# A change to a kernel

A Trainium2 kernel in Tile. Each change is traced through the code before it is run; then its result is given, and at the end why.

## The inputs

From the reference program:

~~~python
D_MODEL = 1024
BATCH = 1
SEQ = 512
DEPTH = 4
DEC_BATCH = 1
DEC_SEQ = 64
PAST_LEN = 128
CHUNK = 64
N_MIXERS = 3
N_RG = (DEPTH + 2) // 3
N_SWA = (DEPTH + 1) // 3
N_FOX = DEPTH // 3
D_FF = 4 * D_MODEL
HEAD_DIM = 64
N_HEADS = D_MODEL // HEAD_DIM
SWA_KV_HEADS = 4
SWA_GROUP = N_HEADS // SWA_KV_HEADS
WINDOW = 128
WIN_CHUNKS = WINDOW // CHUNK
FOX_Q_BLOCK = 128
LRU_WIDTH = D_MODEL
LRU_BLOCKS = 4
LRU_BLOCK_W = LRU_WIDTH // LRU_BLOCKS
CONV_WIDTH = 4
LRU_C = 8.0
N_BUCKETS = 32
MAX_DISTANCE = 128
ALPHA = (2.0 * DEPTH) ** 0.25
BETA = (8.0 * DEPTH) ** -0.25
LN_EPS = 1e-5
ATTN_SCALE = HEAD_DIM ** -0.5
kernel_name = "hybrid_streaming_encoder_step"
~~~

The reference program's inputs, by name, type and shape:

~~~text
x_prompt: float32 [1, 512, 1024]
x_sample: float32 [1, 64, 1024]
state_rg_conv: float32 [2, 1, 3, 1024]
state_rg_h: float32 [2, 1, 1024]
cache_swa_k: float32 [1, 1, 128, 4, 64]
cache_swa_v: float32 [1, 1, 128, 4, 64]
cache_fox_k: float32 [1, 1, 128, 16, 64]
cache_fox_v: float32 [1, 1, 128, 16, 64]
cache_fox_logf: float32 [1, 1, 128, 16]
ln_gain: float32 [4, 2, 1024]
ln_bias: float32 [4, 2, 1024]
ffn_w_up: float32 [4, 1024, 4096]
ffn_w_down: float32 [4, 4096, 1024]
rg_w_in: float32 [2, 1024, 2048]
rg_conv_w: float32 [2, 4, 1024]
rg_conv_b: float32 [2, 1024]
rg_gate_w: float32 [2, 4, 256, 512]
rg_gate_b: float32 [2, 4, 512]
rg_lambda: float32 [2, 1024]
rg_w_out: float32 [2, 1024, 1024]
swa_w_qkv: float32 [1, 1024, 1536]
swa_sinks: float32 [1, 16]
swa_w_out: float32 [1, 1024, 1024]
rel_bias_table: float32 [32, 16]
fox_w_in: float32 [1, 1024, 3088]
fox_b_f: float32 [1, 16]
fox_w_out: float32 [1, 1024, 1024]
~~~

## The kernel

This version passes the check below. Parts that the changes do not touch are left out, as marked.

~~~python
from contextlib import ExitStack
# ... lines 2 to 8 stand in the diff
ALU = mybir.AluOpType
PSUM = bass.MemoryType.PSUM
DRAM = bass.MemoryType.DRAM
P = 128
C = 8
TP = 512
TS = 64
T = TP + TS
NH = T // 2
RT = 580
SO = 515
SLOT = 584
# ... lines 21 to 26 left out
FREE = (AF.Copy, AF.Identity, AF.Square, AF.Relu)
# ... lines 28 to 30 left out
_n = 0
for _name, _w in (("lng", 64), ("lnb", 64), ("cw", 64), ("cb", 16), ("gbr", 16), ("gbi", 16),
                  ("lam", 16), ("h0", 16), ("cst", 48), ("sink", 24), ("bf", 16)):
    _cols[_name] = _n
    _n += _w
NPAR = _n
# ... lines 37 to 58 left out
SIDX = {n: i for i, n in enumerate(SLICES)}
class Load:
    RATE = {"vector": (1.4, 105), "scalar": (1.02, 110), "gpsimd": (2.5, 120)}
    LAT = 150.0
    def __init__(self):
        self.now = 0.0
        self.t = {n: 0.0 for n in self.RATE}
        self.dma = [0.0, 0.0, 0.0]
        self.written, self.used = {}, {}
        self.func = None
    def cost(self, name, n):
        a, b = self.RATE[name]
        return a * n + b
    def pick(self, n, *names):
        return min(names, key=lambda e: max(self.t[e], self.now) + self.cost(e, n))
    def region(self, x):
        s, ap = x.offset, x.ap
        if x.space != DRAM:
            s, ap = s % ap[0][0], ap[1:]
        runs = [(s, s + 1)]
        for d, n in reversed(ap):
            lo, hi = runs[0][0], runs[-1][1]
            if d == 0 or n == 1:
                continue
            if len(runs) == 1 and d <= hi - lo or n * len(runs) > 16:
                runs = [(lo, hi + d * (n - 1))]
            else:
                runs = [(p + d * i, q + d * i) for i in range(n) for p, q in runs]
        return x.tensor.name, runs
    def ready(self, *xs, by=None):
        t = 0.0
        for x in xs:
            k, runs = self.region(x)
            for lo, hi in runs:
                t = max([t] + [w + (e != by) * self.LAT for a, b, w, e in self.written.get(k, ()) if a < hi and lo < b])
        return t
    def account(self, outs, ins, t, e=None):
        for x in ins:
            k = x.tensor.name
            self.used[k] = max(self.used.get(k, 0.0), t)
        for x in outs:
            k, runs = self.region(x)
            w = self.written.get(k, [])
            for lo, hi in runs:
                w = [v for v in w if v[0] < lo or v[1] > hi]
            self.written[k] = w + [(lo, hi, t, e) for lo, hi in runs]
    def reuse(self, old, new):
# ... lines 106 to 121 stand in the diff
            else:
                c = load.cost(name, n) + (5.4 * n if op == "reciprocal" else 0.0) + 95.0 * (len(outs) - 1)
                if name == "scalar" and a[1] not in FREE and a[1] != load.func:
# ... lines 125 to 135 stand in the diff
        for x in out.shape:
            n *= x
        d[0] = max(d[0], load.ready(src, out)) + 60.0
# ... lines 139 to 151 stand in the diff
        self.at = self.out = None
class Net:
    def __init__(self, ctx, tc, a):
        self.tc, self.nc, self.a = tc, Core(tc.nc), a
# ... lines 156 to 163 stand in the diff
        self.tacc = 0.0
        self.pint, self.rot, self.nrot = PINT, ROT, 0
        self.ndma = self.nsplit = self.npe = 0
        self.pend, self.lows = [], []
        self.wst, self.wt, self.turns = {}, {}, {}
    def nm(self, n):
        self.uid += 1
        return f"{n}_{self.uid}"
    def slot(self, n, dt=F32, shape=None):
        return self.sb.tile(shape or [P, SLOT], dt, name=self.nm(n), tag="slot", bufs=self.nslot)
    def half(self, n, dt=F32):
        return self.sb.tile([P, NH + 4], dt, name=self.nm(n), tag="half", bufs=12)
    def tiny(self, n):
        return self.sb.tile([P, 8], F32, name=self.nm(n), tag="tiny", bufs=14)
    def psum(self, tag):
        old = self.turns.get(tag, [])[-2:]
        if len(old) == 2:
            for o in list(self.pend):
                if o.out is None and any(isinstance(x, bass.AP) and x.tensor.name == old[0].tensor.name for x in o.on):
                    self.force(o)
        return self.turn(self.ps.tile([P, 512], F32, name=self.nm(tag), tag=tag, bufs=2), tag, 2)
    def turn(self, t, tag, n):
        h = self.turns.setdefault(tag, [])
        self.load.reuse(h[-n] if len(h) >= n else None, t)
        h.append(t)
        return t
    def pmain(self):
        self.nrot += 1
        return self.psum(self.rot[self.nrot % len(self.rot)])
    paux = pmain
    def par(self, name, i=0, w=1):
# ... lines 195 to 201 stand in the diff
        t = self.turn(self.sb.tile([P, 1024], F32, name=self.nm("ws"), tag="ws", bufs=STG), "ws", STG)
        n = 1024 // parts
        for k in range(parts):
            self.nc.sync.dma_start(t[:, n * k:n * k + n], self.a["w"][self.todo[i]][:, n * k:n * k + n])
            if k < parts - 1:
                yield
        self.wst[i] = t
        self.ndma += 1
    def op(self, f, engines, n, on=(), due=0.0):
        o = Op(f, engines, n, on, due)
        self.pend.append(o)
        self.pend.sort(key=lambda o: o.due)
# ... lines 214 to 220 stand in the diff
                self.force(d)
        if o.out is None:
            self.emit(o)
    def since(self, o):
        if o.at is None:
            if any(isinstance(d, Op) and d.out is None for d in o.on):
                return None
            o.at = self.load.ready(*[x for d in o.on for x in (d.out if isinstance(d, Op) else (d,))])
        return o.at
    def react(self):
        ld = self.load
        while True:
            self.start_jobs()
            for o in self.pend:
                at = self.since(o)
                if at is None:
                    continue
                e = ld.pick(o.n, *o.engines)
                if ld.t[e] <= ld.now + self.horizon and at <= max(ld.t[e], ld.now) + self.slack:
                    self.emit(o)
# ... lines 241 to 245 left out
    def split_ops(self, i, k, f, on, due, engines=DP, read=None):
        e = {}
        def hi(eng):
# ... lines 249 to 251 left out
        def lo(eng):
            l = self.slot("wl", F32R)
            eng.tensor_tensor(l[:, :512], f(), e["h"][:, :512].bitcast(F32), op=ALU.subtract)
            self.wt.setdefault(i, {})[k] = (e["h"], l)
# ... lines 256 to 258 left out
        a = self.op(hi, ("scalar",), 512, on, due - 10)
        self.wops[i, k] = self.op(lo, engines, 512, [a], due)
# ... lines 261 to 266 left out
    def wsplit(self, i, k, engines=DP, due=0.0):
        self.readers.setdefault(i, 2)
        f = self.wst[i][:, 512 * k:512 * k + 512]
        self.split_ops(i, k, lambda: f, [f], due, engines, (i, 1))
    def wpair(self, i, k, due=0.0):
        self.readers.setdefault(i, 7)
        part = lambda n, q: self.wst[i + n][:, 512 * q:512 * q + 512]
        raw = self.sums.setdefault(i, {})
        def tt(n, x, y, op, due):
            on = [raw[v][0] if isinstance(v, int) else v for v in (x, y)]
            get = lambda v: raw[v][1]["t"][:, :512] if isinstance(v, int) else v
            e = {}
            def f(eng):
                e["t"] = self.slot("ss")
                eng.tensor_tensor(e["t"][:, :512], get(x), get(y), op=op)
                self.was_read(i, 2)
                return [e["t"][:, :512]]
            raw[n] = (self.op(f, self.DP, 512, on, due), e)
        if k == 5:
            tt(5, part(1, 0), part(1, 1), ALU.add, due - 30)
# ... lines 287 to 297 left out
    def plan(self):
        self.jobs, self.sums, i = [], {}, 0
        while i < len(self.todo):
            kind, l, m = SLICES[self.todo[i]]
# ... lines 302 to 307 left out
        self.jpos = {(i, k): n for n, (i, k, _) in enumerate(self.jobs)}
        self.njob = self.nused = 0
        self.wops, self.readers, self.dues = {}, {}, {}
    def load_more(self):
        while self.ndma < len(self.todo) and self.ndma < self.nsplit + STG:
            for _ in self.stage():
                pass
    def next_job(self):
        i, k, last = self.jobs[self.njob]
        assert last < self.ndma
        (self.wsplit if k < 2 and last == i else self.wpair)(i, k, due=self.due_of(self.njob))
        self.njob += 1
        return self.wops[i, k]
    def due_of(self, n):
        d = self.dues.get(self.jobs[n][:2])
        if d is None:
            d = self.npe + 24.0 * (n - self.nused)
        return d
    def start_jobs(self):
        self.load_more()
        while self.njob < len(self.jobs) and self.njob < self.nused + 2 * self.ring:
            i, k, last = self.jobs[self.njob]
            if last >= self.ndma or i >= self.cap:
                return
            self.next_job()
    def feed(self, upto=-1):
# ... lines 334 to 337 left out
        while True:
# ... lines 339 to 341 left out
            i, k, last = self.jobs[self.njob]
            if last >= self.ndma:
                assert self.njob > upto
                return
            if self.njob <= upto or i < self.cap and self.njob < self.nused + 2 * self.ring and (
                    self.njob < self.nused + 2 * self.near or self.njob < 24 or
                    n < 2 * self.burst and self.load.ready(self.wst[last]) <= self.load.now):
# ... lines 349 to 358 left out
    def piece(self, i, k):
        n = self.jpos[i, k]
        if self.reacting:
            while self.njob <= n:
                self.load_more()
                self.next_job()
            if self.wops[i, k].out is None:
                self.force(self.wops[i, k])
        elif k not in self.wt.get(i, ()):
            self.feed(n)
        return self.wt[i][k]
    def done(self, *names):
# ... lines 371 to 376 left out
    def task(self, g):
        self.bg.append(g)
    def later(self, f, *on):
        self.mid.append((self.load.ready(*on) + self.margin, f))
    margin = 100.0
    def pump(self, force=False):
        mid, self.mid = self.mid, []
        for t, f in mid:
            if force or t <= self.load.now:
                f()
            else:
                self.mid.append((t, f))
        for g in list(self.bg):
            try:
                next(g)
            except StopIteration:
                self.bg.remove(g)
    def drain(self, tasks=None):
        while any(g in self.bg for g in (tasks if tasks is not None else self.bg)):
            self.pump(True)
    def step(self, mms, n, evac, ps=None, start=True, stop=True, resume=False):
        nc = self.nc
        ps = self.pmain() if ps is None else ps
        last = len(mms) - 1
        for i, (l, r) in enumerate(mms):
            nc.tensor.matmul(ps[:, :n], l, r, start=start and i == 0, stop=stop and i == last, skip_group_check=resume)
# ... lines 403 to 414 left out
    def wmm(self, w, js, rhs):
        out = []
        for j, (rh, rl) in zip(js, rhs):
            hi, lo = (x[j // 4][:, (j % 4) * P:(j % 4) * P + P] for x in w)
# ... lines 419 to 484 left out
    def ln_task(self, half, idx, final=False):
# ... lines 486 to 554 left out
    def res_evac(self, m, first, last, lnidx, final=False):
# ... lines 556 to 577 left out
    def out_evac(self, half, m, first, last, lnidx, ps, final=False):
# ... lines 579 to 584 left out
    def out_step(self, half, name, m, pairs, rhs, first, last, lnidx, final=False):
# ... lines 586 to 610 left out
    def ffn(self, i, final=False):
# ... lines 612 to 617 left out
        for b in range(4):
# ... lines 619 to 652 left out
                def f(half, ps):
                    x = {}
                    def u():
                        if "u" not in x:
                            x["u"] = self.half("u")[:, :NH]
                        return x["u"]
                    square(m, half, u, [ps[:, :NH]], lambda: ps[:, :NH])
                    if half == 1:
                        self.ndown += 1
                        if b == 0 and self.ndown % 2 == 0:
                            self.ring = self.ring_ffn - self.ndown // 2 * (self.ring_ffn - self.ring_str) / 4
# ... lines 664 to 667 left out
            def sums(m, half, x, y, op):
                e = {}
                def add(eng):
                    e["u"] = self.half("u")[:, :NH]
                    eng.tensor_tensor(e["u"], x[:, :NH], y.out[0], op=op)
                    return [e["u"]]
                square(m, half, lambda: e["u"], [self.op(add, ("vector",), NH, [x[:, :NH], y], -1.0)])
            def unit(g):
# ... lines 676 to 683 left out
                def run(p):
                    hi, lo = self.piece(i0, p)
                    mms = []
                    for j, (rh, rl) in enumerate(rhs_of[p]()):
                        wh, wl = (t[:, j * P:j * P + P] for t in (hi, lo))
                        mms += [(wh, rh), (wh, rl), (wl, rh)]
                    n = bank[p]
                    if p in (1, 2, 4, 5):
                        x[n] = self.pmain()
                    elif p == 6:
                        self.force(x[1])
                    elif p == 7:
                        self.force(x[6])
                    elif p == 3:
                        self.force(x[5])
                    def copy(eng):
                        v = self.half("v")[:, :NH]
                        eng.activation(v, x[n][:, :NH], AF.Copy)
                        return [v]
                    def evac(_):
                        if p in (1, 5, 4, 6):
                            x[p] = self.op(copy, ("scalar",), NH, [x[n][:, :NH]], -2.0)
                        elif p == 2:
                            sums(2 * g, 0, x["w"], x[1], ALU.add)
                        elif p == 7:
                            sums(2 * g + 1, 1, x["z"], x[5], ALU.add)
                            sums(2 * g + 1, 0, x["z"], x[4], ALU.subtract)
                        elif p == 3:
                            sums(2 * g, 1, x["y"], x[6], ALU.add)
                    self.step(mms, NH, evac, x[n], p in (1, 2, 4, 5), True, p in (3, 6, 7))
                    self.used(i0, p)
# ... lines 715 to 734 left out
            last = None
            for g in range(4):
                run = unit(g)
# ... lines 738 to 746 left out
                last = run
# ... lines 748 to 763 left out
            if b < 3:
                order = [(1, 0), (1, 1)] + [(h, m) for m in range(2, 8) for h in (0, 1)]
            else:
                order = [(0, m) for m in range(2, 8)] + [(1, m) for m in range(8)]
# ... lines 768 to 775 left out
    def ffn_order(self, i):
# ... lines 777 to 780 left out
        for b in range(4):
# ... lines 782 to 791 left out
            seq = [(0, 1), (0, 2), (0, 5), (0, 4), (0, 6)]
# ... lines 793 to 815 left out
    def split_out(self, name, rhs, lnidx, second):
        def run(half, kh, j):
            for mm in range(2):
                self.out_step(half, name(kh, j), 2 * j + mm, [(4 * mm + c, 4 * kh + c) for c in range(4)], rhs,
                              kh == 0, kh == 1, lnidx)
            if half == 1:
                self.done(name(kh, j))
# ... lines 823 to 836 left out
    def rglru(self, l, lnidx):
# ... lines 838 to 840 left out
        def conv(m):
# ... lines 842 to 850 left out
            h, lo = self.slot("ch", F32R), self.slot("cl", F32R)
# ... lines 852 to 862 left out
            def f(half, ps):
                if half == 0:
                    up[m] = self.slot("up")
                    nc.gpsimd.memset(up[m][:, 0:3], 0.0)
                    nc.gpsimd.tensor_copy(up[m][:, SO:SO + 3], self.par("cst", (l * 8 + m) * 3, 3))
                    nc.gpsimd.memset(up[m][:, SO + 3 + TS:SLOT], 0.0)
                    nc.scalar.activation(up[m][:, 3:3 + NH], ps[:, :NH], AF.Copy)
                else:
                    k = TP - NH
                    copy(up[m][:, 3 + NH:3 + TP], ps[:, :k], k)
                    copy(up[m][:, SO + 3:SO + 3 + TS], ps[:, k:NH], TS)
                    self.task(conv(m))
# ... lines 875 to 921 left out
            def f(half, ps):
                if half == 0:
                    G[m] = self.slot("G")
                copy(G[m][:, half * NH:(half + 1) * NH], ps[:, :NH], NH)
                if half == 1:
                    G2.add(m)
# ... lines 928 to 939 left out
        def late():
# ... lines 941 to 974 left out
        ps = []
# ... lines 976 to 1004 left out
    def setup(self, nslot, todo=None):
        nc = self.nc
        self.nslot = nslot
        self.todo = list(range(len(SLICES))) if todo is None else todo
# ... lines 1009 to 1021 left out
        self.acc = [None, None]
# ... lines 1023 to 1035 left out
        for _ in range(9):
# ... lines 1037 to 1040 left out
        for _ in first:
# ... lines 1042 to 1044 left out
        for _ in range(2):
# ... lines 1046 to 1093 left out
class Net2(Net):
# ... lines 1095 to 1104 left out
    def _att(self):
        self.vready = False
        while self.att_on or self.units or self.flight:
            new = self.units.pop(0) if self.units and self.vready else None
            old = self.flight
            at = lambda n: [u for age, u in old if age == n]
            if new:
                new["qk"]()
            for u in at(2):
                self.transp(u)
            for u in at(3):
                u["av"]()
            for u in at(1):
                u["sc"]()
            if new:
                new["mx"]()
            for u in at(2):
                self.tevac(u)
            for u in at(3):
# ... lines 1124 to 1129 left out
    def att_finish(self):
        self.att_on = False
        while self.units or self.flight:
# ... lines 1133 to 1135 left out
    def qk3x(self, items, start=True, stop=True):
        nc = self.nc
        for i, (a, b) in enumerate(((0, 0), (0, 1), (1, 0))):
            for out, q, k in items:
# ... lines 1140 to 1142 left out
        def f(half, ps):
            if half == 0:
                store[m] = (self.slot("qh", F32R), self.slot("ql", F32R))
            s = slice(half * NH, (half + 1) * NH)
            qh, ql = store[m]
            nc.scalar.activation(qh[:, s], ps[:, :NH], AF.Copy, scale=0.125)
            nc.vector.scalar_tensor_tensor(ql[:, s], ps[:, :NH], 0.125, qh[:, s].bitcast(F32), op0=ALU.mult,
                                           op1=ALU.subtract)
        return f
    def q_sample(self, q):
        nc = self.nc
        qs = self.sb.tile([P, 2, P], F32R, name=self.nm("qs"), tag="qs", bufs=2)
# ... lines 1155 to 1160 left out
    def split2(self, hi, lo, src, eng):
        nc = self.nc
        nc.scalar.activation(hi, src, AF.Copy)
        eng.tensor_tensor(lo, src, hi.bitcast(F32), op=ALU.subtract)
# ... lines 1165 to 1172 left out
    def wait_o(self, ps):
        for p in ps:
            while p not in self.O:
                self.pump(True)
    def transp(self, u):
        u["t"] = [self.psum("t") for _ in range(2)]
# ... lines 1179 to 1198 left out
    def bias_setup(self):
# ... lines 1200 to 1204 left out
        for _ in range(16):
            yield
        ps = self.paux()
# ... lines 1208 to 1216 left out
    def swa(self, lnidx):
# ... lines 1218 to 1222 left out
        kc = self.slot("kc", shape=[P, 2, P])
        nc.sync.dma_start(kc, self.a["skc"])
        kcs = self.slot("kcs", F32R, shape=[P, 2, 2, P])
        self.split2(kcs[:, 0], kcs[:, 1], kc, nc.vector)
        ko = self.slot("ko", shape=[P, 2, 256])
# ... lines 1228 to 1232 left out
            def f(half, ps):
                if half == 0:
                    Kt[g] = (self.slot("kh", F32R), self.slot("kl", F32R))
                s = slice(half * NH, (half + 1) * NH)
                kh, kl = Kt[g]
                nc.scalar.activation(kh[:, s], ps[:, :NH], AF.Copy)
                nc.vector.tensor_tensor(kl[:, s], ps[:, :NH], kh[:, s].bitcast(F32), op=ALU.subtract)
                if half == 1:
                    nc.scalar.activation(ko[:, g, 0:P], ps[:, 384 - NH:TP - NH], AF.Copy)
                    nc.scalar.activation(ko[:, g, P + 64:256], ps[:, TP - NH:NH], AF.Copy)
                    if g == 1:
                        nc.sync.dma_start(self.a["swk"], ko)
            return f
        def bias_load(p):
            bt = self.slot("bt", shape=[P, 2, 256])
# ... lines 1248 to 1256 left out
        def bias_band(p):
            bt = B[p][0]
            nc.gpsimd.tensor_tensor(bt, bt, band[:, :256].unsqueeze(1).to_broadcast([P, 2, 256]), op=ALU.add)
        def pair(p):
# ... lines 1261 to 1264 left out
            def unit(d):
                regions = [(0, 2, 128, 0, 256), (256, 3, 256, 0, 256)] if d else [(128, 0, 0, 128, 128), (256, 1, 0, 0, 256)]
                u = {"n": (512, 512)}
                ops = [(2 * h + i, h, r[0], r[4], r[3]) for h in range(2) for i, r in enumerate(regions)]
                if d == 0:
                    ops += [(4, 0, 0, P, None), (5, 1, 0, P, None)]
                n = len(ops)
                def qk():
# ... lines 1273 to 1276 left out
                    u["s"] = [self.psum("s") for _ in range(2)]
                    for col, b, k0, _, w in regions:
# ... lines 1279 to 1281 left out
                        qq = [x["qs"][:, i] for i in range(2)]
                        self.qk3x([(u["s"][0][:, 0:P], qq, [kcs[:, i, g] for i in range(2)])])
                        self.qk3x([(u["s"][1][:, 0:P], qq, [k[i][:, TP - 64:T] for i in range(2)])])
                def mx():
                    bt, bs = B[p]
                    mx, nm, es, den = (self.tiny(x) for x in ("mx", "nm", "es", "den"))
                    u["nm"] = nm
                    pt = [self.slot("pt", shape=[P, 512]) for _ in range(2)]
                    u.update(pt=pt, es=es, den=den)
                    for i, h, c, w, bc in ops:
                        bb = bs[:, P * h:P * h + P] if bc is None else bt[:, h, bc:bc + w]
                        nc.vector.tensor_tensor_reduce(pt[h][:, c:c + w], u["s"][h][:, c:c + w], bb, 1.0, NEG,
                                                       ALU.add, ALU.max, mx[:, i:i + 1])
                    sk = nsk[:, 3 * p:3 * p + 2].unsqueeze(2).to_broadcast([P, 2, 2])
                    m4 = lambda t: t[:, 0:4].rearrange("p (h b) -> p h b", b=2)
                    nc.vector.scalar_tensor_tensor(m4(nm), m4(mx), -1.0, sk, op0=ALU.mult, op1=ALU.min)
                    nc.vector.tensor_tensor(m4(es), m4(nm), sk, op=ALU.subtract)
                    if d == 0:
                        sks = nsk[:, 3 * p + 2:3 * p + 3]
                        nc.vector.tensor_tensor(nm[:, 4:5], mx[:, 4:5], mx[:, 5:6], op=ALU.max)
                        nc.vector.scalar_tensor_tensor(nm[:, 4:5], nm[:, 4:5], -1.0, sks, op0=ALU.mult, op1=ALU.min)
                        nc.vector.tensor_tensor(es[:, 4:5], nm[:, 4:5], sks, op=ALU.subtract)
                def ex():
                    pt, nm, es, den = u["pt"], u["nm"], u["es"], u["den"]
                    for i, h, c, w, _ in ops:
                        o = pt[h][:, c:c + w]
                        nc.scalar.activation(o, o, AF.Exp, bias=nm[:, min(i, 4):min(i, 4) + 1], accum_out=den[:, i:i + 1])
                    ne = min(n, 5)
                    nc.scalar.activation(es[:, :ne], es[:, :ne], AF.Exp)
                def sc():
                    den, es = u["den"], u["es"]
                    ne = min(n, 5)
                    if d == 0:
                        nc.vector.tensor_tensor(den[:, 4:5], den[:, 4:5], den[:, 5:6], op=ALU.add)
                    nc.vector.tensor_tensor(den[:, :ne], den[:, :ne], es[:, :ne], op=ALU.add)
                    nc.vector.reciprocal(den[:, :ne], den[:, :ne])
                    for i, h, c, w, _ in ops:
                        self.scale(u, "p" if h else "v", h, c, w, min(i, 4))
                def av():
# ... lines 1321 to 1323 left out
                    for _, b, _, _, _ in regions:
                        js = [(1, 0)] if b == 0 else [(2 * (b % 2), b - 1), (2 * (b % 2) + 1, b)]
                        for i, (j, t) in enumerate(js):
# ... lines 1327 to 1335 left out
                u.update(qk=qk, mx=mx, ex=ex, sc=sc, av=av)
# ... lines 1337 to 1341 left out
        for m in range(8):
# ... lines 1343 to 1346 left out
            qi.append((("sq", 0, m), ev))
        vt = [self.slot("v", shape=[P, 2, 256]) for _ in range(3)]
# ... lines 1349 to 1365 left out
        for half in range(2):
# ... lines 1367 to 1375 left out
            else:
# ... lines 1377 to 1381 left out
                self.done(("sv", 0, 0), ("sv", 0, 1))
# ... lines 1383 to 1387 left out
    def fox(self, lnidx):
# ... lines 1389 to 1412 left out
        def fev(t, ps):
            nc.vector.tensor_tensor(zt[:, 16 * t:16 * t + 16], ps[:, 256:272], self.par("bf", 0, 16), op=ALU.add)
            if t == 4:
                self.task(ftask())
        def ftask():
# ... lines 1418 to 1425 left out
            for _ in self.log1p(a_, a_, t1_, t2_):
# ... lines 1427 to 1434 left out
            while not f:
# ... lines 1436 to 1439 left out
            sc = lambda o, d, i: nc.vector.tensor_tensor_scan(o, one[:16, :d.shape[1]], d, i, op0=ALU.mult, op1=ALU.add)
# ... lines 1441 to 1446 left out
            for src, c0, n in ((cc, 0, T), (cs, T, 256)):
                hi, lo = self.slot("fh", F32R), self.slot("fl", F32R)
                self.split2(hi[:16, :n], lo[:16, :n], src[:16, :n], nc.vector)
                nc.sync.dma_start(crow[:, 0, c0:c0 + n], hi[:16, :n].bitcast(F32))
                nc.sync.dma_start(crow[:, 1, c0:c0 + n], lo[:16, :n].bitcast(F32))
            prep(0)
            for _ in range(5):
# ... lines 1454 to 1458 left out
            def f(half, ps):
                if half == 0:
                    Kt[m] = (self.slot("kh", F32R), self.slot("kl", F32R))
                    kf[0] = self.slot("kf")
                s = slice(half * NH, (half + 1) * NH)
                kh, kl = Kt[m]
                nc.scalar.activation(kh[:, s], ps[:, :NH], AF.Copy)
                nc.vector.tensor_copy(kf[0][:, s], ps[:, :NH])
                nc.gpsimd.tensor_tensor(kl[:, s], kf[0][:, s], kh[:, s].bitcast(F32), op=ALU.subtract)
                if half == 1:
                    nc.sync.dma_start(self.a["fxk"][:, m, :], kf[0][:, :T])
            return f
        def cache(p):
            kc[p] = self.half("kc")
            nc.sync.dma_start(kc[p][:, :P], self.a["fkc"][:, p])
            VC[p] = self.sb.tile([P, P], F32, name=self.nm("vc"), tag="vc", bufs=3)
# ... lines 1475 to 1494 left out
        def pair(p):
            q, k = Q[p], Kt[p]
            x = {}
            def unit(blocks, sample):
# ... lines 1499 to 1503 left out
                ops = [(2 * i + h, h, r[1], r[2]) for i, r in enumerate(regs) for h in range(2)]
# ... lines 1505 to 1531 left out
                def mx():
# ... lines 1533 to 1538 left out
                def ex():
                    pt, nm, den = u["pt"], u["nm"], u["den"]
                    for i, h, c0, w in ops:
                        nc.scalar.activation(pt[h][:, c0:c0 + w], u["s"][h][:, c0:c0 + w], AF.Exp, bias=nm[:, i:i + 1],
                                             accum_out=den[:, i:i + 1])
# ... lines 1544 to 1572 left out
            def f(half, ps):
                self.q_evac(Q, m)(half, ps)
                if half == 1:
                    pair(m)
            return f
        def vproj(g, ts=range(5)):
            n = 2 if g else 4
            ws = [self.weight(("fv", g, j)) for j in range(n)]
            if ts[0] == 0:
                vt = [self.slot("v", shape=[P, 2, 256]) for _ in range(3)]
# ... lines 1583 to 1600 left out
            if t == 4:
                self.done(*(("fv", g, j) for j in range(n)))
# ... lines 1603 to 1625 left out
def _tiles(w, k0, nk, m0, nm):
    import numpy as np
# ... lines 1628 to 1631 left out
def pack(inp):
    import numpy as np
    g = {k: np.asarray(v) for k, v in inp.items()}
    cols = lambda heads, w: np.concatenate([np.arange(h * w, h * w + w) for h in heads])
    perm = cols(_pair_heads(), 64)
# ... lines 1637 to 1641 left out
    vf = np.zeros((1024, 512), fox.dtype)
# ... lines 1643 to 1645 left out
    W = np.empty((len(SLICES), P, 1024), fox.dtype)
    for i, (kind, l, m) in enumerate(SLICES):
# ... lines 1648 to 1675 left out
    fm = lambda x: np.ascontiguousarray(x.reshape(x.shape[0], C, P).transpose(2, 1, 0))
    chan = lambda v: np.ascontiguousarray(v.reshape(-1, C, P).transpose(2, 0, 1)).reshape(P, -1)
    x = np.concatenate([g["x_prompt"][0], g["x_sample"][0]], 0)
    prm = np.zeros((P, NPAR), x.dtype)
    def put(name, v):
        prm[:v.shape[0], _cols[name]:_cols[name] + v.shape[1]] = v
# ... lines 1682 to 1710 left out
    return {
        "w": W, "x": fm(x), "prm": prm, "ident": np.eye(P, dtype=np.float32), "band": band, "caus": caus,
# ... lines 1713 to 1719 left out
OUTS = {"y": (P, C, T), "rgc": (P, 2, C, 6), "rgh": (P, 2, C, 2), "swk": (P, 2, 256), "swv": (256, 256),
        "fxk": (P, C, T), "fxv": (T, 1024), "fxf": (16, T)}
def unpack(r):
    import numpy as np
    tok = lambda a: np.ascontiguousarray(a.transpose(2, 1, 0)).reshape(a.shape[2], C * P)
# ... lines 1725 to 1737 left out
def program(tc, a):
    with ExitStack() as ctx:
        ctx.enter_context(tc.manual_schedule())
        n = Net2(ctx, tc, a)
        n.setup(66)
        n.rglru(0, 0)
        n.task(n.bias_setup())
        n.ffn(0)
        n.swa(2)
        n.ffn(1)
        n.fox(4)
        n.ffn(2)
        n.rglru(1, 6)
# ... lines 1751 to 1756 stand in the diff
    from concourse.bass_utils import run_bass_kernel_spmd as _run
    nc = _bacc.Bacc("TRN2", target_bir_lowering=False, num_devices=1)
    arrays = pack(inputs)
    a = {n: nc.dram_tensor(n, v.shape, mybir.dt.from_np(v.dtype), kind="ExternalInput").ap() for n, v in arrays.items()}
    outs = {n: nc.dram_tensor("o_" + n, s, F32, kind="ExternalOutput").ap() for n, s in OUTS.items()}
    with _tile.TileContext(nc) as tc:
        program(tc, {**a, **outs})
    r = _run(nc, [arrays], core_ids=[0])
    return unpack({n: r.results[0]["o_" + n] for n in OUTS})
~~~

## The check

Each version is built for the chip and then run in the instruction-level simulator with its race detector on. The run must end, and the outputs must be finite and agree with the reference within bounds. A version can fail by a data race, a semaphore race, a deadlock, NaN or inf, wrong values, a read of memory that it has not written, or a refusal by the build. The simulator fills memory that was never written with NaN and refuses most reads of bytes that still belong to an earlier tile. Tile gives a tile its slot at its first write; tiles of one tag take their slots in the order in which the code first writes them, while other ready work may be reordered; a deadlock over slots is found when the kernel is built. The race detector takes semaphore waits and drains, with what follows from them, as order. Queue order serves between TensorE's matmuls and transposes, except in the row-tile case below; on another engine it does not order a compute instruction's write after an earlier compute instruction's read, whatever the distance. It also counts as data races, when nothing orders them, two engines on one PSUM bank and 32-partition quadrant, reads included; two matmuls from different row tiles of one tiling mode into one bank and quadrant; and two Pool instructions in which different Q7 cores both read or both write the same 16 partitions, the cores being counted from each operand's start partition. A wait on an engine's compute instruction covers its earlier compute instructions. Most reads of SBUF or PSUM bytes last written under another tensor's name are refused, padding included.

## Change 1, to the kernel above

~~~diff
--- before.py
+++ after.py
@@ -2,7 +2,7 @@
 import concourse.bass as bass
 import concourse.tile as tile
 from concourse import mybir
-from concourse._compat import with_exitstack
+from concourse.tensor_handle import PSumTensorHandle, SBTensorHandle
 F32 = mybir.dt.float32
 F32R = mybir.dt.float32r
 AF = mybir.ActivationFunctionType
@@ -106,16 +106,17 @@
         if old is not None:
             self.written[new.tensor.name] = [(0, 1 << 30, max(self.used.get(old.tensor.name, 0.0), self.ready(old)), None)]
 class Engine:
-    def __init__(self, nc, load, name):
-        self._e, self._l, self._n = getattr(nc, name), load, name
+    def __init__(self, core, *names):
+        self._c, self._l, self._names = core, core.load, names
     def __getattr__(self, op):
-        f, load, name = getattr(self._e, op), self._l, self._n
+        core, load, names = self._c, self._l, self._names
         def call(out, *a, **k):
             outs = [out] + [v for n, v in k.items() if n == "accum_out"]
             ins = [x for x in list(a) + [v for n, v in k.items() if n != "accum_out"] if isinstance(x, bass.AP)]
             n = 1
             for x in (ins[0] if op == "tensor_reduce" else out).shape[1:]:
                 n *= x
+            name = names[0] if len(names) == 1 else load.pick(n, *names)
             dep = load.ready(*ins, out, by=name)
             if name == "tensor":
                 end = load.now = max(load.now, dep) + n / 2.4 * (1 if a[0].dtype == F32R or op == "transpose" else 4) + 11.5
@@ -125,11 +126,11 @@
                     load.func, c = a[1], c + 1283.0
                 end = load.t[name] = max(load.t[name], dep) + c
             load.account(outs, ins, end, name)
-            return f(out, *a, **k)
+            core.plan.add([(e, op) for e in names], out, a, k, outs, ins, n)
         return call
 class Queue:
-    def __init__(self, nc, load):
-        self._e, self._l = nc.sync, load
+    def __init__(self, core):
+        self._c, self._l = core, core.load
     def dma_start(self, out, src):
         load, d = self._l, self._l.dma
         n = 4
@@ -139,13 +140,261 @@
         d[1] = max(d[0], d[1]) + 475.0
         d[2] = max(d[2], d[1] + 650.0) + n / 360.0
         load.account([out], [src], d[2] + 1000.0)
-        return self._e.dma_start(out, src)
+        self._c.plan.add([("sync", "dma_start")], out, (src,), {}, [out], [src], n)
 class Core:
     def __init__(self, nc):
-        self.load = Load()
+        self.load, self.plan = Load(), Plan(nc)
         for n in ("tensor", "vector", "scalar", "gpsimd"):
-            setattr(self, n, Engine(nc, self.load, n))
-        self.sync = Queue(nc, self.load)
+            setattr(self, n, Engine(self, n))
+        self.sync = Queue(self)
+    def any(self, *names):
+        return Engine(self, *names)
+class Tile:
+    def __init__(self, pool, shape, dt, name, tag, bufs):
+        self.pool, self.shape, self.dt, self.name, self.tag, self.bufs = pool, shape, dt, name, tag, bufs
+        self.real, self.ops, self.left, self.idx = None, [], 0, 0
+    def get(self):
+        if self.real is None:
+            self.real = self.pool.tile(self.shape, self.dt, name=self.name, tag=self.tag, bufs=self.bufs)
+        return self.real
+class Pool:
+    def __init__(self, pool, plan, handle):
+        self.pool, self.plan, self.handle = pool, plan, handle
+    def tile(self, shape, dt, name, tag, bufs):
+        self.plan.tile(Tile(self.pool, shape, dt, name, tag, bufs))
+        return self.handle(name=name, shape=shape, dtype=dt).ap()
+class Item:
+    __slots__ = ("alts", "out", "a", "k", "n", "pe", "pred", "succ", "tiles", "late", "at", "wait", "end", "seq", "func", "r32", "cols")
+class Plan:
+    LAT = {"tensor": 230.0, "vector": 110.0, "scalar": 110.0, "gpsimd": 130.0, "sync": 0.0}
+    AHEAD = 48
+    def __init__(self, nc):
+        self.nc, self.items, self.tiles, self.tags, self.acc = nc, [], {}, {}, {}
+    def tile(self, t):
+        self.tags.setdefault(t.tag, []).append(t)
+        self.tiles[t.name] = t
+    def region(self, x):
+        s, ap = x.offset, x.ap
+        p0, p1 = 0, 1
+        if x.space != DRAM:
+            p0 = s // ap[0][0]
+            p1 = p0 + ap[0][1]
+        return p0, p1, Load.region(None, x)[1]
+    def add(self, alts, out, a, k, outs, ins, n):
+        o = Item()
+        o.alts, o.out, o.a, o.k, o.n, o.seq = alts, out, a, k, n, len(self.items)
+        o.pe = alts[0][0] == "tensor"
+        o.pred, o.succ, o.tiles = set(), [], []
+        o.at = o.end = None
+        o.func = a[1] if alts[0][0] == "scalar" and a[1] not in FREE else None
+        o.r32 = o.pe and (a[0].dtype == F32R or alts[0][1] == "transpose")
+        o.cols = a[0].shape[-1] if o.pe else 0
+        rw = [(x, False) for x in ins] + [(x, True) for x in outs]
+        if o.pe and k.get("start") is False:
+            rw.append((out, False))
+        for x, w in rw:
+            name = x.tensor.name
+            t = self.tiles.get(name)
+            if t is not None and t not in o.tiles:
+                o.tiles.append(t)
+                t.ops.append(o)
+                t.left += 1
+            p0, p1, runs = self.region(x)
+            rec = self.acc.setdefault(name, [])
+            keep = []
+            for r in rec:
+                q0, q1, lo, hi, other, ow = r
+                if other is not o and (w or ow) and p0 < q1 and q0 < p1 and any(l < hi and lo < h for l, h in runs):
+                    o.pred.add(other)
+                    if w and p0 <= q0 and q1 <= p1 and any(l <= lo and hi <= h for l, h in runs):
+                        continue
+                keep.append(r)
+            self.acc[name] = keep + [(p0, p1, l, h, o, w) for l, h in runs]
+        self.items.append(o)
+    def cost(self, o, alt):
+        e, op = alt
+        n = o.n
+        if e == "tensor":
+            return max(n / 2.4 + 11.5, 110.0 if o.cols > 64 else 56.0) if o.r32 else max(4 * n / 2.4, 4 * 27.0) + 11.5
+        if e == "scalar":
+            return 1.02 * n + 110.0 + (95.0 if "accum_out" in o.k else 0.0)
+        if e == "gpsimd":
+            return 2.5 * n + 120.0 if op == "tensor_tensor" else 1.2 * n + 100.0
+        if e == "sync":
+            return 60.0
+        if op == "scalar_tensor_tensor":
+            return 1.85 * n + 90.0
+        return (6.8 if op == "reciprocal" else 1.35) * n + 100.0
+    def lat(self, p, o):
+        e, f = p.alts[0][0], o.alts[0][0]
+        return 0.0 if e == f == "tensor" else 40.0 if e == f else self.LAT[e]
+    def run(self):
+        items = self.items
+        for g, q in self.tags.items():
+            self.tags[g] = q = sorted((t for t in q if t.ops), key=lambda t: t.ops[0].seq)
+            for i, t in enumerate(q):
+                t.idx = i
+        for o in items:
+            o.wait = len(o.pred)
+            for p in o.pred:
+                p.succ.append(o)
+        extra = {}
+        for q in self.tags.values():
+            for t in q:
+                if t.idx >= t.bufs and t.ops:
+                    u = q[t.idx - t.bufs]
+                    for x in u.ops:
+                        if x.seq < t.ops[0].seq:
+                            extra.setdefault(x, []).append(t.ops[0])
+        clock = 0.0
+        nominal = {}
+        for o in items:
+            if o.pe:
+                nominal[o] = clock
+                clock += self.cost(o, o.alts[0])
+        for o in reversed(items):
+            c = min(self.cost(o, x) for x in o.alts)
+            if o.alts[0][0] == "sync":
+                c += 2600.0 + o.n / 360.0
+            late = nominal[o] if o.pe else clock + 20000.0 + 0.001 * o.seq
+            for x in o.succ + extra.get(o, []):
+                if not o.pe:
+                    late = min(late, x.late - self.lat(o, x) - c)
+            o.late = late
+        self.simulate()
+    def simulate(self):
+        import heapq
+        from bisect import bisect_left
+        names = ("tensor", "scalar", "vector", "gpsimd", "sync")
+        free = {n: 0.0 for n in names}
+        cand = {n: [] for n in names}
+        func = [None]
+        dma = [0.0, 0.0]
+        room = {g: q[0].bufs for g, q in self.tags.items()}
+        todo = {g: [t.idx for t in q] for g, q in self.tags.items()}
+        heap = [(0.0, 0, None)]
+        count = 1
+        pes = [o for o in self.items if o.pe]
+        head = 0
+        done = set()
+        def offer(o):
+            for e, _ in o.alts:
+                cand[e].append(o)
+        def gets(o):
+            for t in o.tiles:
+                if t.left > 0 and t.tag_free:
+                    g = todo[t.tag]
+                    if room[t.tag] < 1 + bisect_left(g, t.idx):
+                        return False
+            return True
+        for q in self.tags.values():
+            for t in q:
+                t.tag_free = True
+        for o in self.items:
+            o.at = 0.0
+            if not o.wait:
+                offer(o)
+        order = []
+        left = len(self.items)
+        while left:
+            now, _, rel = heapq.heappop(heap)
+            if rel is not None:
+                room[rel] += 1
+            while heap and heap[0][0] <= now:
+                _, _, rel = heapq.heappop(heap)
+                if rel is not None:
+                    room[rel] += 1
+            again = True
+            while again:
+                again = False
+                for e in names:
+                    if free[e] > now:
+                        continue
+                    best, key = None, None
+                    soon = None
+                    if e == "tensor":
+                        while head < len(pes) and pes[head].end is not None:
+                            head += 1
+                        last = pes[min(head + self.AHEAD, len(pes)) - 1].seq if head < len(pes) else -1
+                    for o in cand[e]:
+                        if e == "tensor" and o.seq > last:
+                            continue
+                        if o.at > now:
+                            soon = o.at if soon is None else min(soon, o.at)
+                            continue
+                        k = (o.late + (1500.0 if o.func and o.func != func[0] else 0.0), o.seq)
+                        if (key is None or k < key) and gets(o):
+                            best, key = o, k
+                    if best is None:
+                        if soon is not None:
+                            heapq.heappush(heap, (soon, count, None))
+                            count += 1
+                        continue
+                    o = best
+                    alt = next(x for x in o.alts if x[0] == e)
+                    c = self.cost(o, alt)
+                    if len(o.alts) > 1 and e == "gpsimd":
+                        v = max(free["vector"], now) + self.cost(o, o.alts[0])
+                        for x in cand["vector"]:
+                            if x is not o and x.at <= now and x.late <= o.late and gets(x):
+                                v += self.cost(x, x.alts[0])
+                        if v <= now + c:
+                            soon = max(free["vector"], now + 50.0)
+                            heapq.heappush(heap, (soon, count, None))
+                            count += 1
+                            continue
+                    if o.func and o.func != func[0]:
+                        func[0] = o.func
+                        c += 1283.0
+                    o.alts = [alt]
+                    end = now + c
+                    free[e] = end
+                    if e == "sync":
+                        dma[0] = max(now + 60.0, dma[0]) + 475.0
+                        dma[1] = max(dma[1], dma[0] + 650.0) + o.n / 330.0
+                        end = dma[1] + 1000.0
+                    o.end = end
+                    order.append(o)
+                    left -= 1
+                    for n in names:
+                        if o in cand[n]:
+                            cand[n].remove(o)
+                    for t in o.tiles:
+                        if t.tag_free:
+                            t.tag_free = False
+                            room[t.tag] -= 1
+                            todo[t.tag].remove(t.idx)
+                            t.until = 0.0
+                        t.left -= 1
+                        t.until = max(t.until, end + self.LAT[e])
+                        if not t.left:
+                            heapq.heappush(heap, (t.until, count, t.tag))
+                            count += 1
+                    for x in o.succ:
+                        x.wait -= 1
+                        x.at = max(x.at, end + self.lat(o, x))
+                        if not x.wait:
+                            offer(x)
+                    heapq.heappush(heap, (free[e], count, None))
+                    count += 1
+                    again = True
+            assert heap or not left, "no engine can go on"
+        self.order = order
+        for o in order:
+            self.emit(o)
+    def emit(self, o):
+        def real(x):
+            if not isinstance(x, bass.AP):
+                return x
+            t = self.tiles.get(x.tensor.name)
+            if t is None:
+                return x
+            r = t.get()
+            if x.dtype != r.dtype:
+                r = r.bitcast(x.dtype)
+            return bass.AP(tensor=r.tensor, offset=x.offset, ap=x.ap)
+        e, op = o.alts[0]
+        getattr(getattr(self.nc, e), op)(real(o.out), *[real(x) for x in o.a], **{n: real(x) for n, x in o.k.items()})
 class Op:
     def __init__(self, f, engines, n, on, due):
         self.f, self.engines, self.n, self.on, self.due = f, engines, n, on, due
@@ -156,8 +405,8 @@
         self.load = self.nc.load
         pool = lambda n, **k: ctx.enter_context(tc.tile_pool(name=n, bufs=1, **k))
         self.per = pool("per")
-        self.sb = pool("sb")
-        self.ps = pool("ps", space=PSUM)
+        self.sb = Pool(pool("sb"), self.nc.plan, SBTensorHandle)
+        self.ps = Pool(pool("ps", space=PSUM), self.nc.plan, PSumTensorHandle)
         self.dr = pool("dr", space=DRAM)
         self.uid = 0
         self.bg, self.mid = [], []
@@ -195,7 +444,7 @@
         c = _cols[name] + i
         return self.prm[:, c:c + w]
     def pick(self, n, *names):
-        return getattr(self.nc, self.load.pick(n, *names))
+        return self.nc.any(*names)
     ring, cap = 6, 10 ** 6
     def stage(self, parts=1):
         i = self.ndma
@@ -214,7 +463,7 @@
         return o
     def emit(self, o):
         self.pend.remove(o)
-        o.out = o.f(self.pick(o.n, *o.engines))
+        o.out = o.f(self.nc.any(*o.engines))
     def force(self, o):
         for d in o.on:
             if isinstance(d, Op) and d.out is None:
@@ -1751,6 +2000,7 @@
         n.states()
         n.ffn(3, final=True)
         n.finish()
+        n.nc.plan.run()
 def kernel(**inputs):
     import concourse.bacc as _bacc
     import concourse.tile as _tile
~~~

### Trace

1. The diff, hunk by hunk.
- Imports: the two tensor handle classes replace `with_exitstack`.
- `Engine`: holds a tuple of engine names; a call still forms `outs` and `ins`, but now records through `core.plan.add(...)` instead of issuing.
- `Queue`: DMA calls are recorded in the same way.
- `Core`, `any`, `Tile`, `Pool`, `Item`: stand-in tiles with a fake handle; the real tile is made at first emission.
- `Plan`: builds a dependence graph from access regions, schedules per engine under slot limits, then emits in the chosen order.
- `Net`: pools `sb` and `ps` (tags slot, half, tiny, ws, qs, vc, s, t and the rest) go through the stand-ins; `per` and `dr` stay real.
- `pick` and `emit`: `pick` returns a multi-engine object, and `emit` passes one to `o.f`.
- `program`: calls `n.nc.plan.run()` after `n.finish()`.

2. Stand-in addressing. Question: does the emitted operand name the same bytes? `real` rebuilds `bass.AP(tensor=r.tensor, offset=x.offset, ap=x.ap)` on a tile made with the same shape and dtype, bitcast if `x.dtype != r.dtype`. Both dtypes printed for these tiles are 4 bytes wide, so element offsets agree. Tiles from `per` and DRAM give `t is None` and pass through. The handles' constructors are outside the printed text; nothing printed contradicts the call.

3. Slots. Question: can the planner stop at `assert heap or not left`? A tile takes a slot only if `room[t.tag] < 1 + bisect_left(g, t.idx)` is false. With tag tiny (`bufs=14`) at the start, `room=14`: index 0 needs 1, index 1 needs 2 while index 0 is unplaced, index 13 needs 14. After any tile j is placed, room is at least the number of unplaced tiles below j. Take the earliest unfinished recorded item: its predecessors are finished, and its tile, if new, has no lower unplaced one, so it needs room 1. Either a later tile was placed and left that room, or the live tiles are those that the recorded order itself has live. A PE item in this position is `pes[head]`, inside the `AHEAD = 48` window. The suspicion closes on the reservation line.

4. Region edges. In `add`, a conflict is `(w or ow)` with overlapping partitions and runs, so RAW, WAR and WAW are covered for whatever is listed in `rw`. A record is dropped only if the new write covers it and has it in `pred`, so order follows transitively. The graph is therefore as good as the split into `ins` and `outs`. That split now decides order; formerly the issue order in the program decided, and Tile found dependences from the instruction itself.

5. The split itself. The lines are
`outs = [out] + [v for n, v in k.items() if n == "accum_out"]` and
`ins = [x for x in list(a) + [...] if isinstance(x, bass.AP)]`.
Every positional AP after the first is called an input. Question: does any call pass a second output by position? Exponentials use `accum_out=den[:, i:i + 1]`, a keyword, so they are recorded as writes. The sliding-window `mx()` does not:
`nc.vector.tensor_tensor_reduce(pt[h][:, c:c + w], u["s"][h][:, c:c + w], bb, 1.0, NEG, ALU.add, ALU.max, mx[:, i:i + 1])`.
The last operand is where the maximum goes, and it lands in `a`. Its record is `(mx[:, i:i+1], False)`, a read.

6. Follow one unit by hand, d = 1. `ops` has four entries, i = 0, 1 for h = 0 and i = 2, 3 for h = 1. Four reduce items are recorded; each writes a piece of `pt[h]` and "reads" mx column 0, 1, 2 or 3. Next comes
`nc.vector.scalar_tensor_tensor(m4(nm), m4(mx), -1.0, sk, ...)`.
Its `rw` is mx[0:4] read, nsk read, nm[0:4] write. Against the mx records, `w` is False and `ow` is False four times, so no edge is added. nm is a new tile. The only predecessors left are writers of nsk. For d = 0 the same holds for `tensor_tensor(nm[:, 4:5], mx[:, 4:5], mx[:, 5:6])`: no edge to the reduces with i = 4 and 5.
No recorded item writes mx at all in this function, so nothing can supply the missing edge.

7. Does the scheduler in fact reverse the pair? Each reduce waits for score matmuls into tag s, which wait for the q and k projections after the first RG-LRU and FFN. The nm item waits for nsk alone. nsk's producing lines are left out, but its use as one sliced table shows nothing per unit. At any free vector time the loop over `cand[e]` considers only items with `o.wait` zero; the reduce is not among them until its matmuls are done, while nm is. `key` is `(late, seq)` among ready items only, so a moment when no other vector item is ready with a smaller deadline selects it. Slot check: mx and nm are the unit's first tiny tiles; even reserving lower indices, 14 slots admit the earliest units. `t.tag_free` becomes False for mx at this item, although it is only read.

8. Could Tile repair the order? The end of `simulate` walks `self.order`, and `emit` issues the instructions in that order. For the nm item, `real(m4(mx))` calls `t.get()`, making a tile with no write issued before it. Tile derives RAW from earlier accesses; a later reduce only becomes a WAR successor. The instruction therefore reads mx bytes that nobody has written under that name. The bytes are unwritten, or left by another tile in a reused tiny slot; both are what the check refuses.

9. Matmul groups, remaining place. For d = 0, bank `u["s"][0]` holds groups at columns 0:128, 128:256 and 256:512, and `add` orders PE items by columns only. Question: can one group's first matmul come between another's? With ql late, the third product of a group can wait while the next group's first, using only qh, is ready inside the 48-item window. The Trainium skill's PSUM page says that `first_mm` clears the bits of the whole bank over the written quadrants, so the waiting matmul would then overwrite its partial sum. The matmul flags at lines 1140 to 1142 are left out and it depends on timing: possible, and met after step 8.

10. Engine choice. `o.alts = [alt]` fixes one engine before emission. The printed vector/gpsimd alternatives are SBUF operations such as `lo` in `split_ops`; no printed one touches PSUM. Closed for the printed lines.

11. Weighing. Slots and addresses hold. The lost write of `mx` is structural: the graph has no edge from reduce to consumer, and readiness favours the consumer by a wide margin. The group interleaving is a second, schedule-dependent fault. The first met should be the read of mx before any write, reported as a read of unwritten memory.

Verdict before the run: it reads memory that it has not written, or goes out of bounds (chance of passing: 7 in 100).

### Result

The version read memory that it had not written, or went out of bounds.

~~~text
RuntimeError: Attempt to read data for sbuf tensor mx_1334_98 (id: 21) accessed memory that's uninitialized
~~~

## Trying a fix

Steps 5 to 8 found this fault. The tensor `mx_1334_98` in the message is a tile named by `self.tiny("mx")`, read while uninitialized; the numbers 1334, 98 and 21 identify it. A repair must record the positional maximum as a write. Step 9's bank order is mended too.

~~~diff
--- before.py
+++ after.py
@@ -191,4 +191,8 @@
         o.cols = a[0].shape[-1] if o.pe else 0
         rw = [(x, False) for x in ins] + [(x, True) for x in outs]
+        if alts[0][1] == "tensor_tensor_reduce" and isinstance(a[-1], bass.AP):
+            rw.append((a[-1], True))
+        if o.pe and out.tensor.name in self.tiles:
+            o.pred.update(x for x in self.tiles[out.tensor.name].ops if x.pe)
         if o.pe and k.get("start") is False:
             rw.append((out, False))
~~~

Each reduce now records its column of `mx` as written, so the `nm` items wait for it in both kinds of unit. TensorE items on one PSUM tile keep their recorded order, so no group's clear falls inside another group. Both edges point backwards in recorded order and add no cycle or slot. What remains is a hidden fault: another undeclared output in left-out lines, a Pool core race, or a slot deadlock in the new order. Chance of passing: 66 in 100.

The patched version passed the check.

The run confirms that recording the maximum as a write closes the uninitialized read; the patched version was not run on a chip. The bank edges went in with it, untested alone. "so no group's clear falls inside another group" holds only if the recorded order keeps groups apart, and the flags in `qk3x` are left out. Transposes that need no order within a tile lose their freedom. The `call` inside `Engine.__getattr__` still misfiles `mx` in its estimates; its `outs` line is another place to mend.

## Why change 1 failed

The deciding rule is in the code: `Plan.add` makes an edge only where one of two overlapping accesses is recorded as a write. In the passing kernel calls were issued at once in written order, reduce first, so the misfiling touched only cost estimates.

A chip would meet the fault too: by the emitted order `nm` would be computed from stale bytes, so the softmax shift would be wrong (not run). In the printed lines the same `nm` shifts the scores and the sink term, so a finite wrong shift cancels in the ratio unless an exponential or their sum overflows, or exponentials that matter to the ratio vanish. Whether the outputs are harmed therefore depends on the stale bytes.

The trace in hindsight. Steps 5 to 8 decided it, with the right cause and tensor.

Step 7's early readiness rests on the left-out producers of `nsk`. Its slot check rests on left-out lines as well: `gets` reserves room for every unplaced tile of tag tiny that was recorded earlier, whichever code made it, so 14 slots alone do not show that the earliest units are admitted. The result settles that some read of `mx` came before its write.

Step 9's second fault, a group's first matmul between another's in one bank, is not settled by the runs. The patched version keeps the TensorE items of each PSUM tile in recorded order, but no run had the `mx` write recorded without those edges.

To carry over. When a change makes recorded read and write lists decide instruction order, check every call with a second output, above all one passed by position, against the rule that sorts operands into outputs and inputs.
